# A change to a kernel

A Trainium2 kernel in Tile. Each change is traced through the code before it is run; then its result is given, and at the end why.

## The inputs

From the reference program:

~~~python
D_MODEL = 1024
BATCH = 1
SEQ = 256
DEPTH = 1
HEAD_DIM = 64
A_HEADS = 6
IDX_HEADS = 8
IDX_DIM = 64
A_TOPK_MAX = 256
A_Q_BLOCK = 128
B_SLOTS = 4
B_PATTERNS = ((128, 1), (512, 4), (2048, 16))
B_GROUPS = 3
B_PAD = 2048
B_Q_BLOCK = 64
C_HEADS = 6
C_BLOCK = 256
C_TOPK = 3
C_Q_CHUNK = 32
N_BUCKETS = 32
MAX_DISTANCE = 2048
N_BIAS_HEADS = A_HEADS + B_GROUPS * B_SLOTS + C_HEADS
D_FF = 4 * D_MODEL
PLE_DIM = 256
N_BRANCH = 3
ALPHA = (2 * DEPTH) ** 0.25
BETA = (8 * DEPTH) ** -0.25
LN_EPS = 1e-5
NEG = -1e30
IN_WIDTHS = (
    A_HEADS * HEAD_DIM, HEAD_DIM, HEAD_DIM,
    IDX_HEADS * IDX_DIM, IDX_DIM, IDX_HEADS,
    B_GROUPS * B_SLOTS * HEAD_DIM, B_SLOTS * HEAD_DIM, B_SLOTS * HEAD_DIM,
    C_HEADS * HEAD_DIM, C_HEADS * HEAD_DIM, C_HEADS * HEAD_DIM,
)
D_IN = sum(IN_WIDTHS)
SPLIT_POINTS = tuple(int(c) for c in np.cumsum(IN_WIDTHS)[:-1])
kernel_name = "hybrid_dsa_dilated_moba_deepnorm"
_drawn_inputs = setup_inputs
def setup_inputs(seed: int = 0) -> dict:
    key = jax.random.key(seed)
    ks = jax.random.split(key, 20)
    def nrm(k, shape, fan_in, gain=1.0):
        return jax.random.normal(k, shape, jnp.float32) * (gain * fan_in ** -0.5)
    def small(k, shape, s=0.02):
        return jax.random.normal(k, shape, jnp.float32) * s
    a_w = A_HEADS * HEAD_DIM
    b_w = B_SLOTS * HEAD_DIM
    c_w = C_HEADS * HEAD_DIM
    return {
        "x": jax.random.normal(ks[0], (BATCH, SEQ, D_MODEL), jnp.float32),
        "p": jax.random.normal(ks[1], (DEPTH, BATCH, SEQ, PLE_DIM), jnp.float32),
        "w_in": nrm(ks[2], (DEPTH, D_MODEL, D_IN), D_MODEL),
        "w_gate": nrm(ks[3], (DEPTH, D_MODEL, N_BRANCH * D_MODEL), D_MODEL),
        "w_br_a": nrm(ks[4], (DEPTH, a_w, D_MODEL), a_w, BETA),
        "w_br_b": nrm(ks[5], (DEPTH, b_w, D_MODEL), b_w, BETA),
        "w_br_c": nrm(ks[6], (DEPTH, c_w, D_MODEL), c_w, BETA),
        "w_out": nrm(ks[7], (DEPTH, D_MODEL, D_MODEL), D_MODEL, BETA),
        "ln1_g": 1.0 + small(ks[8], (DEPTH, D_MODEL)),
        "ln1_b": small(ks[9], (DEPTH, D_MODEL)),
        "w_up": nrm(ks[10], (DEPTH, D_MODEL, D_FF), D_MODEL, BETA),
        "w_down": nrm(ks[11], (DEPTH, D_FF, D_MODEL), D_FF, BETA),
        "w_ple_gate": nrm(ks[12], (DEPTH, D_MODEL, D_MODEL), D_MODEL),
        "w_ple": nrm(ks[13], (DEPTH, PLE_DIM, D_MODEL), PLE_DIM, BETA),
        "ln2_g": 1.0 + small(ks[14], (DEPTH, D_MODEL)),
        "ln2_b": small(ks[15], (DEPTH, D_MODEL)),
        "rel_bias": small(ks[16], (N_BUCKETS, N_BIAS_HEADS), 0.1),
    }
def setup_inputs(seed=0):
    import zlib
    import numpy as np
    out = dict(_drawn_inputs(seed))
    spreads = {}
    factors = {'ln1_g': 23.368,
     'ln1_b': 22.182,
     'ln2_g': 23.767,
     'ln2_b': 23.732,
     'rel_bias': 8.0,
     'p': 3.133,
     'w_ple_gate': 4.668,
     'w_ple': 3.118}
    for name, (base, spread) in spreads.items():
        noise = np.random.default_rng([zlib.crc32(name.encode()), seed]).standard_normal(out[name].shape)
        drawn = base * np.exp(spread * noise) if base else spread * noise
        out[name] = __import__('jax').numpy.asarray(drawn.astype(out[name].dtype))
    for name, factor in factors.items():
        out[name] = (out[name] * factor).astype(out[name].dtype)
    return out
~~~

## The kernel

This version passes the check below.

~~~python
import math
from contextlib import ExitStack
import numpy as np
import concourse.bass as bass
import concourse.tile as tile
from concourse import mybir
from concourse._compat import with_exitstack
F32 = mybir.dt.float32
F32R = mybir.dt.float32r
ALU = mybir.AluOpType
AF = mybir.ActivationFunctionType
AX = mybir.AxisListType
PSUM = bass.MemoryType.PSUM
DRAM = bass.MemoryType.DRAM
D = 1024
S = 256
KT = D // 128
DH = 64
N_BUCKETS = 32
MAX_DISTANCE = 2048
N_BIAS = 24
TOPK = 64
ALPHA = 2.0 ** 0.25
EPS = 1e-5
NEG = -1e30
GONE = -3e38
N_U = 384
AQ, AK, AV, IQ, IK, IW, BQ, BK, BV, CQ, CK, CV = (
    0, 384, 448, 512, 1024, 1088, 1096, 1864, 2120, 2376, 2760, 3144)
AHEAD = 4
FIRST = 4
DV = 640
EARLY = 6
TASKS = ("4 va 5 g 6 7 g 8 g g 9 g 10 11 g 12 g g vb g 13 14 g g 15 16 g g 17 18 g g "
         "19 g c 20 g c g c 21 g c g c g c g g g c c a a a a o o o o").split()
class Apart:
    def __init__(self, t, at):
        self.t, self.at = t, at
    def __getitem__(self, key):
        o = self.at[key[1].start // 128]
        return self.t[:, o:o + 128]
    def runs(self, a, b):
        i, end = a // 128, b // 128
        while i < end:
            j = i + 1
            while j < end and self.at[j] - self.at[j - 1] == self.at[i + 1] - self.at[i]:
                j += 1
            yield 128 * i, 128 * j
            i = j
    def view(self, a, b):
        i, n = a // 128, (b - a) // 128
        step = self.at[i + 1] - self.at[i] if n > 1 else 128
        t = self.t[:, self.at[i]:self.at[i] + n * step]
        return t.rearrange("p (k c) -> p k c", c=step)[:, :, 0:128]
def blocks(t, a, b):
    return (t.view(a, b) if isinstance(t, Apart) else
            t[:, a:b].rearrange("p (k c) -> p k c", c=128))
class Weights:
    def __init__(self, tc, raw, part):
        self.tc, self.nc = tc, tc.nc
        self.raw, self.part = raw, part
        self.units, self.done, self.parts, self.after = [], 0, {}, ()
        self.subs, self.copies, self.loads = [], [], []
    def add(self, src, n, hi=None, lo=None, stage=None, by="v", urgent=0, at=(0, 0)):
        i = len(self.units)
        self.units.append((src, n, hi, lo, stage, by, urgent, at))
        return i
    def _split(self, u):
        nc = self.nc
        src, n, hi, lo, r, by, _, at = self.units[u]
        if callable(src):
            r = src()
        elif r is None:
            r = self.raw.tile([128, 1024], F32, name="raw", tag="raw")[:, :n]
        if not callable(src):
            self.loads.append(nc.sync.dma_start(r, src).ins)
        if hi is None:
            hi = self.part.tile([128, 1088], F32R, name="whi", tag="whi")
            lo = self.part.tile([128, 1216], F32R, name="wlo", tag="wlo")
            hi, lo = (t[:, o:o + n] if isinstance(o, int) else Apart(t, o)
                      for t, o in zip((hi, lo), at))
        for a, b in hi.runs(0, n) if isinstance(hi, Apart) else ():
            i = nc.scalar.copy(blocks(hi, a, b), blocks(r, a, b))
        if not isinstance(hi, Apart):
            i = nc.scalar.copy(hi, r)
        self.copies.append(i.ins)
        if by == "d":
            nc.scalar.mul(lo, r, -1.0)
            self.subs.append(nc.gpsimd.dma_start(lo, r, accum_op=ALU.add).ins)
            self.parts[u] = (hi, lo)
            return
        c = n if by == "v" else by * n // 1024
        for e, c0, c1 in ((nc.vector, 0, c), (nc.gpsimd, c, n)):
            if not isinstance(lo, Apart):
                if c0 < c1:
                    x = slice(c0, c1)
                    i = e.tensor_tensor(lo[:, x], r[:, x], hi[:, x].bitcast(F32),
                                        op=ALU.subtract)
                continue
            for x in lo.runs(c0, c1):
                i = e.tensor_tensor(blocks(lo, *x), blocks(r, *x), blocks(hi, *x).bitcast(F32),
                                    op=ALU.subtract)
        self.subs.append(i.ins)
        self.parts[u] = (hi, lo)
    def get(self, i, ahead=AHEAD):
        while self.done <= min(i + ahead, len(self.units) - 1):
            with ExitStack() as held:
                held.enter_context(self.tc.high_priority(offset=self.units[self.done][6]))
                ins = self.after
                if self.units[self.done][2] is not None:
                    ins = (*ins, self.copies[-1], self.subs[-1])
                for x in ins:
                    held.enter_context(self.tc.issue_after(x))
                self._split(self.done)
            self.done += 1
        return self.parts.pop(i)
@with_exitstack
def hybrid_layer(ctx: ExitStack, tc: tile.TileContext, x0, xn, pT, wqk, wva, wvb, wg, wbc, wba,
                 wout, wup, wdn, wpg, wple, lnrow, rel, gone, out):
    nc = tc.nc
    pe, act, dve, pool = nc.tensor, nc.scalar, nc.vector, nc.gpsimd
    keep = ctx.enter_context(tc.tile_pool(name="keep", bufs=1))
    raw = ctx.enter_context(tc.tile_pool(name="raw", bufs=5))
    part = ctx.enter_context(tc.tile_pool(name="part", bufs=5))
    queries = ctx.enter_context(ExitStack())
    qpool = queries.enter_context(tc.tile_pool(name="q", bufs=8))
    dram = ctx.enter_context(tc.tile_pool(name="dr", bufs=1, space=DRAM))
    mm = ctx.enter_context(tc.tile_pool(name="mm", bufs=3, space=PSUM))
    banks = ctx.enter_context(tc.tile_pool(name="banks", bufs=1, space=PSUM))
    W = Weights(tc, raw, part)
    def turns(ids):
        while True:
            for i in ids:
                yield banks.tile([128, 512], F32, name=f"b{i}", tag=f"b{i}")
    ps_s, ps_t, ps_v, ps_a = turns((0, 1, 2)), turns((3,)), turns((4,)), turns((0, 1, 3, 2, 4))
    ident = keep.tile([128, 128], F32, name="ident")
    pool.memset(ident, 0.0)
    eye = pool.affine_select(ident, ident, pattern=[[-1, 128]], compare_op=ALU.not_equal, fill=1.0,
                             base=0, channel_multiplier=1)
    half = keep.tile([128, 1], F32, name="half")
    warm = keep.tile([128, 1], F32, name="warm")
    ph = keep.tile([128, 2, S], F32R, name="ph")
    pl = keep.tile([128, 2, S], F32R, name="pl")
    pool.memset(half, -0.5)
    with tc.high_priority(offset=1000):
        act.activation(warm, half, AF.Exp)
    t = banks.tile([128, 512], F32, name="b4", tag="b4")
    for _ in range(13):
        pe.transpose(t[:, 0:128], ident, ident)
    pin = tc.keep_in_program_order
    def prod(ps, a, b, first, last, hold=False, more=False, low=2):
        terms = [(0, 0), (0, 1)]
        terms.insert(low, (1, 0))
        for n, (x, y) in enumerate(terms):
            i = pe.matmul(ps, lhsT=a[x], rhs=b[y], start=first and n == 0, stop=last and n == 2,
                          skip_group_check=more)
            if hold and n == 0:
                pin(i)
        return i
    def wide(t, cs):
        h, o = cs.start // 512 * 512, cs.start % 512 // 2
        t = t[:, h:h + 512].rearrange("p (a c) -> p c a", a=2)
        return t[:, o:o + (cs.stop - cs.start) // 2]
    def pairs(ps):
        return ps.rearrange("p (c a) -> p c a", a=2)
    def inturn(t):
        return t.rearrange("p (a c) -> p c a", a=2)
    def order(ps):
        return ps.rearrange("p (c a) -> p a c", a=2)
    def halves(t):
        return t.rearrange("p (a c) -> p a c", a=2)
    def gemm(ps, units, xs, k=0, ahead=AHEAD):
        for u in units:
            hi, lo = W.get(u, ahead)
            for o in range(0, hi.shape[1], 128):
                prod(pairs(ps), (hi[:, o:o + 128], lo[:, o:o + 128]), xs[k], k == 0, k == len(xs) - 1,
                     low=TURN["g"][k])
                k += 1
    mid = ctx.enter_context(ExitStack())
    pm = mid.enter_context(tc.tile_pool(name="pm", bufs=1))
    one = ctx.enter_context(ExitStack())
    right = lambda n, b: one.enter_context(tc.tile_pool(name=n, bufs=b, side="right"))
    p1, k1, kp = (right(n, b) for n, b in (("p1", 1), ("k1", 2), ("kp", 3)))
    xh = p1.tile([128, KT, S], F32R, name="xh")
    xl = p1.tile([128, KT, S], F32R, name="xl")
    xs = [(inturn(xh[:, k]), inturn(xl[:, k])) for k in range(KT)]
    n_u = [0]
    G = pm.tile([128, 24, S], F32, name="G")
    early = G.rearrange("p i s -> p (i s)").rearrange("p (u c) -> p u c", c=1024)
    def add(*a, at=(0, 0), by=DV):
        i = n_u[0]
        n_u[0] += 1
        stage = early[:, i - 5] if 5 <= i < 5 + EARLY else None
        return W.add(*a, by=by if i < 58 or by == "d" else "v", at=at, stage=stage)
    LOW = {"g": (8, 168, 328, 488, 648, 776, 904, 1032), "c": (40, 200, 360, 520, 648),
           "a": (40, 200, 360, 520, 680, 840)}
    TURN = {"g": (0, 2, 1, 2, 2, 0, 1, 2), "c": (2, 0, 2, 1, 2), "a": (2, 1, 2, 2, 2, 0)}
    u_q = [[] for _ in range(FIRST)]
    u_g, u_bc, u_ba, u_out = [], [], [], []
    for t in TASKS:
        if t == "va":
            u_va = [add(wva[i], 656) for i in range(4)]
        elif t == "vb":
            u_vb = [add(wvb[i], 768, at=(56, 56)) for i in range(4)]
        elif t in "gcao":
            u, w, n = {"g": (u_g, wg, 1024), "c": (u_bc, wbc, 640), "a": (u_ba, wba, 768),
                       "o": (u_out, wout, 1024)}[t]
            u.append([add(w[len(u)], n, at=(40, LOW[t]) if t in LOW else (0, 0),
                          by=615 if t == "c" else DV)])
        else:
            u_q.append([add(wqk[int(t) - FIRST], 1024, at=(40, LOW["g"]))])
    def toeplitz(h0, step):
        t = tp.tile([128, 3, 256], F32, name="T", tag="T")
        for i in range(3):
            nc.sync.dma_start(t[:, i], bass.AP(
                tensor=tabd.tensor, offset=tabd.offset + (h0 + i * step) * N_U + 1,
                ap=[[1, 128], [1, 256]]))
        return t
    def natural(t, i, a, b):
        return t[:, i, 256 - b:256 - a][:, ::-1]
    pts = [p1.tile([128, 3, 2, 128], F32R, name=f"pt{i}") for i in range(2)]
    idx = p1.tile([128, 384], F32, name="idx")
    am = p1.tile([128, 384], F32, name="am")
    V = p1.tile([128, 2, 11, 128], F32R, name="V")
    iw = p1.tile([128, 2, 8], F32, name="iw")
    relt = pm.tile([128, 56], F32, name="gap")[0:N_BIAS, 0:N_BUCKETS]
    tab = am[0:N_BIAS]
    with tc.issue_after(eye.ins):
        pool.dma_start(relt, rel)
    far = idx[0:N_BIAS, 128:384]
    b = _buckets()
    ends = np.nonzero(np.diff(b, append=-1))[0] + 1
    with tc.issue_after(pool.tensor_copy(far[:, 0:16], relt[:, 0:16]).ins):
        pool.dma_start(tab, gone)
    for k, (n0, n1) in enumerate(zip(ends[15:-1], ends[16:])):
        pool.tensor_copy(far[:, n0:n1], relt[:, 16 + k:17 + k].to_broadcast([N_BIAS, n1 - n0]))
    pool.tensor_tensor(tab[:, 128:384], tab[:, 128:384], far, op=ALU.subtract)
    tabd = dram.tile([N_BIAS, N_U], F32, name="tabd")
    pool.dma_start(tabd, tab)
    pool.memset(idx, 0.0)
    pool.affine_select(idx[:, 0:128], idx[:, 0:128], pattern=[[-1, 128]], compare_op=ALU.is_ge,
                       fill=NEG, base=0, channel_multiplier=1)
    pool.affine_select(idx[:, 128:384], idx[:, 128:384], pattern=[[-1, 256]],
                       compare_op=ALU.is_ge, fill=NEG, base=128, channel_multiplier=1)
    QC = (slice(0, 128), slice(128, 384))
    def mmbank(shape):
        t = mm.tile([128, 512], F32, name="mm", tag="mm")
        return t[:, 0:256] if shape == 256 else t
    last = [None, None]
    banks_first = [False]
    def freed(*ins):
        if banks_first[0]:
            W.after = tuple(i.ins for i in ins)
        return ins[0].ins
    def q_pair(ps, scale=-0.125):
        q = qpool.tile([128, 2, S], F32R, name="q", tag="q")
        hi, lo, ps = halves(q[:, 0]), halves(q[:, 1]), order(ps)
        i = (act.mul(hi, ps, scale),
             dve.scalar_tensor_tensor(lo, ps, scale, hi.bitcast(F32), op0=ALU.mult,
                                      op1=ALU.subtract))
        freed(*i)
        last[:] = (x.ins for x in i)
        return q
    def k_pair(a, b=None):
        k = (kp if b is None else k1).tile([128, 2, S], F32R, name="k", tag="k")
        for d, ps in ((slice(0, 128), a),) if b is None else ((slice(0, 64), a),
                                                             (slice(64, 128), b)):
            hi, lo, ps = halves(k[d, 0]), halves(k[d, 1]), order(ps)
            freed(act.copy(hi, ps), dve.tensor_tensor(lo, ps, hi.bitcast(F32), op=ALU.subtract))
        return k
    n_g, n_c = [0], [0]
    def fill(what):
        for w in what:
            if w == "g":
                ps = mmbank(256)
                gemm(ps, u_g[n_g[0]], xs)
                freed(act.activation(halves(G[:, n_g[0]]), order(ps), AF.Tanh, scale=0.5))
                n_g[0] += 1
                continue
            f = n_c[0]
            n_c[0] += 1
            hi, lo = W.get(u_bc[f][0])
            ps = mmbank(512).rearrange("p (i s) -> p i s", i=2)
            for i, (k0, k1) in enumerate(((3, 5), (5, 8))):
                for k in range(k0, k1):
                    c = slice((k - 3) * 128, (k - 2) * 128)
                    prod(pairs(ps[:, i]), (hi[:, c], lo[:, c]),
                         (inturn(op[:, k, 0]), inturn(op[:, k, 1])), k == k0,
                         k == k1 - 1, low=TURN["c"][k - 3])
            g = G[:, 3 * f + 1:3 * f + 3]
            g, ps = ([halves(g[:, i]) for i in range(2)], [order(ps[:, i]) for i in range(2)])
            for i, o in ((1, ps[1]), (0, g[0])):
                dve.scalar_tensor_tensor(o, g[i], 1.0, ps[i], op0=ALU.add, op1=ALU.mult)
            freed(dve.tensor_tensor(g[0], g[0], ps[1], op=ALU.add))
    def feat(f, ahead=AHEAD):
        ps = mmbank(256)
        gemm(ps, u_q[f], xs, ahead=ahead)
        if f > 8:
            next(side, None)
        return ps
    def logits(k, *qs, hs=(1, 0)):
        ss = [next(ps_s if n < 3 else ps_t)[:, 0:384] for n in range(2 * len(qs))]
        with tc.high_priority(offset=500):
            for n, q in enumerate(qs):
                for b in ((0, 1), (1, 0))[n]:
                    c = slice(b * 128, (b + 1) * 128)
                    for i, (x, y) in enumerate(((1, 0), (0, 0), (0, 1))):
                        for h in hs:
                            d = slice(64 * h, 64 * h + 64)
                            m = pe.matmul(ss[2 * n + h][:, QC[b]], lhsT=q[d, x, c],
                                          rhs=k[d, y, 0:128 * (b + 1)], start=i == 0, stop=i == 2)
                            if b or n or i or h != hs[0]:
                                tc.keep_in_program_order(m)
        return ss
    op = pm.tile([128, 8, 2, S], F32R, name="op")
    def values(units, n, h0, heads, withiw):
        pss = [mmbank(512) for _ in range(2)]
        done = []
        for i in range(4):
            hi, lo = W.get(units[i], AHEAD - (i == 3))
            for j in range(2):
                k = 2 * i + j
                c = slice(j * n, (j + 1) * n)
                for b in range(2):
                    t = slice(b * 128, (b + 1) * 128)
                    done.append(prod(pairs(pss[b][:, :n]), (xh[:, k, t], xl[:, k, t]),
                                     (inturn(hi[:, c]), inturn(lo[:, c])),
                                     k == 0, k == KT - 1).ins)
        v_out(pss, n, h0, heads, withiw)
        return done
    def v_out(pss, n, h0, heads, withiw):
        for b in range(2):
            src = pss[b][:, :heads * DH].rearrange("p (h d) -> p h d", d=DH)
            if withiw:
                act.copy(iw[:, b], pss[b][:, heads * DH:n])
            freed(act.copy(V[:, b, h0:h0 + heads, 0:DH], src),
                  dve.tensor_tensor(V[:, b, h0:h0 + heads, DH:128], src,
                                    V[:, b, h0:h0 + heads, 0:DH].bitcast(F32), op=ALU.subtract))
    n_pt = [0]
    def attend(P, vh, o, h):
        pt = pts[n_pt[0] % 2]
        n_pt[0] += 1
        t = next(ps_t)[:, 0:384]
        for i in range(3):
            pe.transpose(t[:, 128 * i:128 * i + 128], P[:, 128 * i:128 * i + 128], ident)
        x = t.rearrange("p (b c q) -> p b q c", b=3, q=2)
        hi, lo = (pt[:, :, y].rearrange("p b (q c) -> p b q c", q=2) for y in range(2))
        act.copy(hi, x)
        dve.tensor_tensor(lo, x, hi.bitcast(F32), op=ALU.subtract)
        v = next(ps_v)
        for i, (b0, b1) in enumerate(((0, 2), (2, 3))):
            pe.matmul(v[:, 256 * i:].rearrange("p (m c q) -> p m c q", c=64, q=2), lhsT=V[:, i, vh],
                      rhs=pt[:, b0:b1].rearrange("p b a (q c) -> p (b a) c q", q=2),
                      start=i == 0, stop=i == 1)
        v = v.rearrange("p (b a t) -> p b a t", b=2, a=2)
        x = wk2.tile([64, 2, 2, 128], F32, name="ov", tag="ov")
        act.copy(x, v[64:128])
        dve.tensor_tensor(x, v[0:64], x, op=ALU.add)
        dve.tensor_tensor(o[64 * h:64 * h + 64].rearrange("p (b t) -> p b t", b=2), x[:, :, 0],
                          x[:, :, 1], op=ALU.add)
    def pair_out(o, kt):
        act.copy(op[:, kt, 0], o)
        dve.tensor_tensor(op[:, kt, 1], o, op[:, kt, 0].bitcast(F32), op=ALU.subtract)
    def scale_rows(P, den):
        r = sm.tile([128, 2], F32, name="r", tag="r")
        dve.reciprocal(r, den)
        for b in range(2):
            act.mul(P[:, QC[b]], P[:, QC[b]], r[:, b:b + 1])
    def head(s, t0, t1, vh, o, h):
        e = wk.tile([128, 384], F32, name="e", tag="e")
        mx = sm.tile([128, 2], F32, name="mx", tag="mx")
        den = sm.tile([128, 2], F32, name="den", tag="den")
        for b, t in enumerate((t0, t1)):
            dve.tensor_tensor_reduce(e[:, QC[b]], s[h][:, QC[b]], t, op0=ALU.add, op1=ALU.min,
                                     scale=1.0, scalar=-GONE, accum_out=mx[:, b:b + 1])
        for b in range(2):
            act.activation(e[:, QC[b]], e[:, QC[b]], AF.Exp, bias=mx[:, b:b + 1], scale=-1.0,
                           accum_out=den[:, b:b + 1])
        scale_rows(e, den)
        attend(e, vh, o, h)
    def slots(qs, k, Ts, vh, o, adds, two):
        es = [wk2.tile([128, 3, 384], F32, name="eb", tag="eb") for _ in range(2)]
        mxs = [sm.tile([128, 2, 3], F32, name="mxb", tag="mxb") for _ in range(2)]
        for g in range(3):
            if two and g == 0:
                s = logits(k, qs[1], qs[0])
                s, ss = s[2:], s[:2]
            else:
                s = ss if two and g == 1 else logits(k, qs[g])
            for h in range(2):
                for b, t in enumerate((natural(Ts[h], g, 128, 256), natural(Ts[h], g, 0, 256))):
                    dve.tensor_tensor_reduce(es[h][:, g, QC[b]], s[h][:, QC[b]], t, op0=ALU.add,
                                             op1=ALU.min, scale=1.0, scalar=-GONE,
                                             accum_out=mxs[h][:, b, g:g + 1])
        for h in range(2):
            e = es[h]
            m = sm.tile([128, 2], F32, name="mx", tag="mx")
            den = sm.tile([128, 2], F32, name="den", tag="den")
            dve.tensor_reduce(m, mxs[h], axis=AX.X, op=ALU.min)
            for b in range(2):
                act.activation(e[:, :, QC[b]], e[:, :, QC[b]], AF.Exp, bias=m[:, b:b + 1],
                               scale=-1.0, accum_out=den[:, b:b + 1])
            adds.tensor_tensor(e[:, 0], e[:, 0], e[:, 1], op=ALU.add)
            adds.tensor_tensor(e[:, 0], e[:, 0], e[:, 2], op=ALU.add)
            scale_rows(e[:, 0], den)
            attend(e[:, 0], vh + h, o, h)
    with ExitStack() as begin:
        st = begin.enter_context(tc.tile_pool(name="st", bufs=1, side="right"))
        sh = st.tile([128, KT, FIRST * 128], F32R, name="sh")
        st.tile([128, 32], F32, name="gap")
        sl = st.tile([128, KT, FIRST * 128], F32R, name="sl")
        st.tile([128, 16], F32, name="pad")
        g0 = G.rearrange("p i s -> p (i s)").rearrange("p (k c) -> p k c", k=KT)
        cut = [((0, 384), (384, 768)) if k == 0 else ((0, 768),) for k in range(KT)]
        with tc.high_priority(offset=1000):
            for k in range(KT):
                for i, (a, b) in enumerate(cut[k]):
                    e = nc.scalar if i else nc.sync
                    e.dma_start(g0[:, k, a:b], x0[k, :, a:b])
            for k in range(KT):
                act.copy(xh[:, k], g0[:, k, 0:S])
                for a, b in cut[k]:
                    a = max(a, S)
                    act.copy(sh[:, k, a - S:b - S], g0[:, k, a:b])
                dve.tensor_tensor(xl[:, k], g0[:, k, 0:S], xh[:, k].bitcast(F32), op=ALU.subtract)
                dve.tensor_tensor(sl[:, k], g0[:, k, S:], sh[:, k].bitcast(F32), op=ALU.subtract)
        first = [next(ps_s if f < 3 else ps_t)[:, 0:S] for f in range(FIRST)]
        for k in range(KT):
            for i, (w, x) in enumerate(((sh, xh), (sh, xl), (sl, xh))):
                for f in range(FIRST):
                    pe.matmul(pairs(first[f]), lhsT=w[:, k, 128 * f:128 * f + 128],
                              rhs=inturn(x[:, k]),
                              start=k == i == 0, stop=k == KT - 1 and i == 2)
        iq = [q_pair(ps, 0.125) for ps in first]
    tp, wk, wk2, sm = (right(n, b) for n, b in (("tp", 3), ("wk", 3), ("wk2", 2), ("sm", 6)))
    ps = feat(4)
    kI, kA = k_pair(ps[0:64], ps[0:64]), k_pair(ps[64:128], ps[64:128])
    done = values(u_va, 328, 0, 5, True)
    def visit(j, s):
        r = wk2.tile([128, 768], F32, name="ri", tag="eb")
        r = r.rearrange("p (h k) -> p h k", h=2)
        for h in range(2):
            with tc.issue_after(W.copies[10]) if j == 3 else ExitStack():
                act.activation(r[:, h], s[h], AF.Relu)
            n = 2 * j + h
            dve.scalar_tensor_tensor(idx[:, QC[1]], r[:, h, QC[1]], iw[:, 1, n:n + 1],
                                     idx[:, QC[1]], op0=ALU.mult, op1=ALU.add)
            act.mul(r[:, h, QC[0]], r[:, h, QC[0]], iw[:, 0, n:n + 1])
            pool.tensor_tensor(idx[:, QC[0]], idx[:, QC[0]], r[:, h, QC[0]], op=ALU.add)
        yield
    for j in range(4):
        if j % 2:
            s = s[2:]
        else:
            with tc.issue_after(done[14]):
                s = logits(kI, iq[j], iq[j + 1], hs=((1, 0), (0, 1))[j // 2])
        rows = visit(j, s)
        if j < 3:
            for _ in rows:
                pass
    def topk():
        for r in range(TOPK // 8):
            with tc.issue_after(last[1]):
                for b in range(2):
                    m8 = sm.tile([128, 8], F32, name="m8", tag="m8")
                    dve.max(m8, idx[:, QC[b]])
                    dve.match_replace(idx[:, QC[b]], in_to_replace=m8, in_values=idx[:, QC[b]],
                                      imm_value=GONE)
            yield
        dve.tensor_scalar(am, idx, -2e38, -NEG, op0=ALU.is_gt, op1=ALU.mult)
    side = topk()
    def opair():
        return wk2.tile([128, S], F32, name="o", tag="o")
    for j in range(2):
        ps = feat(5 + 4 * j, AHEAD - 1)
        k = k_pair(ps)
        fill("g")
        if j == 0:
            for _ in rows:
                pass
        qs = []
        for g in range(3):
            qs.append(q_pair(feat(6 + 4 * j + g)))
            if g:
                fill("g")
        o = opair()
        with tc.issue_after(W.loads[13]):
            Ts = [toeplitz(6 + 2 * j + h, 4) for h in range(2)]
        slots(qs, k, Ts, 1 + 2 * j, o, (pool, dve)[j], j == 0)
        pair_out(o, 3 + j)
        banks_first[0] = True
        fill("g")
    pr = tp.tile([128, 3, 256], F32, name="T", tag="T")[:, 0:2]
    nc.sync.dma_start(pr, pT)
    act.copy(ph, pr)
    dve.tensor_tensor(pl, pr, ph.bitcast(F32), op=ALU.subtract)
    values(u_vb, 384, 5, 6, False)
    fill("g")
    for j in range(3):
        ps = feat(13 + 2 * j)
        k = k_pair(ps)
        q = q_pair(feat(14 + 2 * j))
        s = logits(k, q)
        o = opair()
        for h in range(2):
            n = 2 * j + h
            if n % 3 == 0:
                T = toeplitz(18 + n, 1)
            head(s, natural(T, n % 3, 128, 256), natural(T, n % 3, 0, 256), 5 + n, o, h)
            fill("g")
        pair_out(o, 5 + j)
    for _ in side:
        pass
    T = None
    q = q_pair(feat(19))
    for j in range(3):
        s = logits(kA, q)
        o = opair()
        for h in range(2):
            n = 2 * j + h
            if n % 3 == 0:
                T = toeplitz(n, 1)
            ta = wk.tile([128, 384], F32, name="ta", tag="ta")
            with tc.issue_after(W.subs[-3]):
                pool.tensor_tensor(ta[:, 0:128], natural(T, n % 3, 128, 256), am[:, 0:128],
                                   op=ALU.add)
                pool.tensor_tensor(ta[:, 128:384], natural(T, n % 3, 0, 256), am[:, 128:384],
                                   op=ALU.add)
            head(s, ta[:, 0:128], ta[:, 128:384], 0, o, h)
            if h and j < 2:
                q = q_pair(feat(20 + j))
            fill("gc")
        pair_out(o, j)
    fill("gggcc")
    W.after = ()
    one.close()
    p2 = ctx.enter_context(tc.tile_pool(name="p2", bufs=1, side="right", reuse_waits="tile"))
    store = p2.tile([128, 14080], F32R, name="store")
    rows1 = p2.tile([128, 2, D], F32, name="rows1")
    p2.tile([128, 256], F32, name="gap")
    X = p2.tile([128, 2, D], F32, name="X", tag="X")
    PL = p2.tile([128, 2, D], F32, name="PL", tag="PL")
    p2.tile([128, 72], F32, name="pad")
    def row_load(t, i, e=act):
        e.dma_start(t, lnrow[i:i + 2].rearrange("r d -> (r d)").partition_broadcast(128)
                    .rearrange("p (r d) -> p r d", r=2))
    with tc.issue_after(W.loads[-1]):
        row_load(rows1, 0, nc.sync)
    wo = store[:, 0:8192].rearrange("p (k a c) -> p k a c", k=4, a=2)
    u_out = [u[0] for u in u_out]
    u_out += [add(wout[4 + i], 1024, wo[:, i, 0], wo[:, i, 1]) for i in range(4)]
    u_ple = [add(wple[i], 1024) for i in range(2)]
    u_pg = [add(wpg[i], 1024) for i in range(8)]
    UP = 64, 80
    u_up = [[add(wup[i], 1024, at=UP)] for i in range(32)]
    H = (slice(0, 512), slice(512, 1024))
    class Wide:
        def __init__(self, units, stat, cut=(H, H)):
            self.units, self.stat, self.cut, self.ws = units, stat, cut, {}
            self.acc = [[next(ps_a) for _ in H] for _ in range(2)]
        def get(self, k, ahead=AHEAD):
            if k not in self.ws:
                self.ws[k] = W.get(self.units[k], ahead)
        def go(self, acc, k, b, cs, first, last, hold=False, more=False):
            hi, lo = self.ws[k]
            prod(pairs(acc), self.stat(k, b), (wide(hi, cs), wide(lo, cs)), k == first, k == last,
                 hold, more)
        def step(self, k, ahead=AHEAD, bs=(0, 1), last=None, whole=None):
            self.get(k, ahead)
            for b in bs:
                for c, cs in enumerate(H):
                    end = (whole or len(self.units)) if cs in self.cut[b] else last
                    self.go(self.acc[b][c], k, b, cs, 0, end - 1)
        def finish(self, ks, done, spare):
            for k in ks:
                self.ws[k] = W.get(self.units[k], min(AHEAD, ks[-1] - k + spare))
            for b in range(2):
                for c, cs in enumerate(self.cut[b]):
                    whole = cs in H
                    acc = self.acc[b][c] if whole else mmbank(256)
                    for k in ks:
                        self.go(acc, k, b, cs, 0 if whole else ks[0], ks[-1])
                    done(b, c, acc)
    T2 = (slice(0, 128), slice(128, 256))
    mt, made = [], []
    def merge(p):
        hi, lo = W.get(u_ba[p][0])
        ps = mmbank(512).rearrange("p (f s) -> p f s", f=2)
        for f in range(2):
            for k in range(3):
                c = slice((3 * f + k) * 128, (3 * f + k + 1) * 128)
                prod(pairs(ps[:, f]), (hi[:, c], lo[:, c]),
                     (inturn(op[:, k, 0]), inturn(op[:, k, 1])), k == 0, k == 2,
                     low=TURN["a"][3 * f + k])
        g6 = G[:, 6 * p:6 * p + 6].rearrange("p (f i) s -> p f i s", f=2)
        g = g6[:, :, 0]
        for f in range(2):
            o = halves(g[:, f])
            dve.scalar_tensor_tensor(o, o, 1.0, order(ps[:, f]), op0=ALU.add, op1=ALU.mult)
        dve.tensor_tensor(g, g, g6[:, :, 1], op=ALU.add)
        for f in range(2):
            o = 8192 + 512 * (2 * p + f)
            m = store[:, o:o + 512].rearrange("p (a s) -> p a s", a=2)
            i = (act.mul(m[:, 0], g[:, f], 0.5),
                 dve.scalar_tensor_tensor(m[:, 1], g[:, f], 0.5, m[:, 0].bitcast(F32),
                                          op0=ALU.mult, op1=ALU.subtract))
            mt.append(m)
            made.append([x.ins for x in i])
    outp = Wide(u_out, lambda k, b: (mt[k][:, 0, T2[b]], mt[k][:, 1, T2[b]]))
    for p in range(4):
        merge(p)
    for k in range(4):
        W.after = made[5] if k == 3 else made[3][1:]
        outp.step(k)
    W.after = ()
    mid.close()
    queries.close()
    p3 = ctx.enter_context(tc.tile_pool(name="p3", bufs=1, reuse_waits="tile"))
    w2 = ctx.enter_context(tc.tile_pool(name="w2", bufs=2, reuse_waits="tile"))
    s2 = ctx.enter_context(tc.tile_pool(name="s2", bufs=4, reuse_waits="tile"))
    more = p3.tile([128, 4096], F32R, name="more")
    Y = p3.tile([128, 2, D], F32, name="Y")
    x1 = p3.tile([128, 2, KT, 2, 128], F32R, name="x1", tag="x1")
    with tc.issue_after(W.loads[-1]):
        nc.sync.dma_start(X, xn)
    st = {}
    def stats(y, b, c, n):
        if c == 0:
            st[b] = s2.tile([128, 3, 6], F32, name="st", tag="st")
        pin(dve.bn_stats(st[b][:, c], y))
        if c < n - 1:
            return None
        mv = s2.tile([128, 2], F32, name="mv", tag="mv")
        rs = s2.tile([128, 1], F32, name="rs", tag="rs")
        pin(dve.bn_aggr(mv, st[b][:, 0:n]))
        pin(dve.tensor_scalar(rs, mv[:, 1:2], EPS, None, op0=ALU.add))
        pool.tensor_tensor(rs, rs, half, op=ALU.pow)
        return mv, rs
    def norm1(dst, y, mr, rows, cs):
        return dve.scalar_tensor_tensor(dst, y, mr[0][:, 0:1], rows[:, 0, cs], op0=ALU.subtract,
                                        op1=ALU.mult)
    def norm2(dst, mr, rows, cs, src=None):
        return dve.scalar_tensor_tensor(dst, dst if src is None else src, mr[1], rows[:, 1, cs], op0=ALU.mult,
                                        op1=ALU.add)
    mr, pt = {}, {}
    def n1(b, c):
        pin(norm1(Y[:, b, H[c]], Y[:, b, H[c]], mr[b], rows1, H[c]))
    def n2(b, c):
        return pin(norm2(Y[:, b, H[c]], mr[b], rows1, H[c]))
    def ln1(b, c, acc):
        y = Y[:, b, H[c]]
        pin(dve.scalar_tensor_tensor(y, X[:, b, H[c]], ALPHA, acc, op0=ALU.mult, op1=ALU.add))
        if (b, c) == (1, 0):
            n2(0, 0)
        mr[b] = stats(y, b, c, 2)
        if (b, c) == (0, 1):
            n1(0, 0)
    def turn(b, c, ps):
        pt[b, c] = ps = ps.rearrange("p (k t) -> p k t", t=128)
        for k in range(4):
            pin(pe.transpose(ps[:, k], Y[:, b, (4 * c + k) * 128:(4 * c + k + 1) * 128], ident))
        return act.copy(x1[:, b, 4 * c:4 * c + 4, 0], ps)
    def low(b, c):
        k = slice(4 * c, 4 * c + 4)
        return pin(dve.tensor_tensor(x1[:, b, k, 1], pt[b, c], x1[:, b, k, 0].bitcast(F32),
                                     op=ALU.subtract))
    outp.finish((4, 5, 6, 7), ln1, 5)
    wp = [W.get(u, 0) for u in u_ple]
    for i in range(4):
        if i == 3:
            turn(0, 0, next(ps_a))
            low(0, 0)
        b, cs = i // 2, H[i % 2]
        t = slice(b * 128, (b + 1) * 128)
        ps = mmbank(512)
        for k in range(2):
            prod(pairs(ps), (ph[:, k, t], pl[:, k, t]), (wide(wp[k][0], cs), wide(wp[k][1], cs)),
                 k == 0, k == 1, True)
        act.mul(PL[:, b, cs], ps, 0.5)
    def ple(b, c, acc):
        sg = w2.tile([128, D], F32, name="sg", tag="a8")[:, 0:512]
        act.activation(sg, acc, AF.Tanh, scale=0.5)
        p = PL[:, b, H[c]]
        dve.scalar_tensor_tensor(p, sg, 1.0, p, op0=ALU.add, op1=ALU.mult)
        dve.scalar_tensor_tensor(acc, Y[:, b, H[c]], ALPHA, p, op0=ALU.mult, op1=ALU.add)
    pg = Wide(u_pg, lambda k, b: (x1[:, b, k, 0], x1[:, b, k, 1]))
    def gate(k, b, c):
        pg.get(k, 0)
        pg.go(pg.acc[b][c], k, b, H[c], 0, 7, True)
    def split(k, *after):
        W.after = after
        pg.get(k, 0)
    n1(1, 0)
    n2(1, 0)
    n1(0, 1)
    gate(0, 0, 0)
    gate(0, 0, 1)
    gate(1, 0, 0)
    i0 = turn(1, 0, mmbank(512))
    i1 = low(1, 0)
    gate(1, 0, 1)
    split(2, i1.ins)
    def some(k, b, c, terms):
        for x, y in terms:
            pin(pe.matmul(pairs(pg.acc[b][c]), lhsT=pg.stat(k, b)[x], rhs=wide(pg.ws[k][y], H[c]),
                          start=False, stop=False))
    for c in range(2):
        some(2, 0, c, ((0, 0), (1, 0)))
    for k in range(2):
        for c in range(2):
            gate(k, 1, c)
    n2(0, 1)
    n1(1, 1)
    i1 = n2(1, 1)
    split(3, i1.ins)
    split(4, i1.ins)
    for c in range(2):
        some(2, 0, c, ((0, 1),))
    for c in range(2):
        gate(2, 1, c)
    i0 = [turn(b, 1, mmbank(512)) for b in range(2)]
    i1 = [low(b, 1) for b in range(2)]
    W.after = i0[1].ins, i1[1].ins
    pg.get(5)
    W.after = ()
    for k in range(3, 8):
        pg.step(k)
    for b in range(2):
        for c in range(2):
            ple(b, c, pg.acc[b][c])
    SEQ = ((0, 1), 2, 3, 6, (4, 5), 7, (8, 9), 10, (11, 12), 13, (14, 15), 16, (17, 18), 19,
           (20, 21), 22, 23, 24, 25)
    LATE = range(26, 32)
    PAIRS = [k for k in SEQ if isinstance(k, tuple)]
    hT, at, room = {}, 0, 0
    for k in (*SEQ, *LATE):
        i = PAIRS.index(k) if k in PAIRS else -1
        n = 512 if i < 0 else 1792
        if i in (0, 1):
            t = p2.tile([128, 2048], F32R, name=("X", "PL")[i], tag=("X", "PL")[i])[:, 0:n]
        elif i in (2, 3) or k == 2:
            t = more[:, room:room + n]
            room += n
        else:
            t = store[:, at:at + n]
            at += n
        hT[k] = t.rearrange("p (a c) -> p a c", a=2)
    assert at <= 14080 and room <= 4096
    wr, wt = {}, {}
    def load(i):
        wr[i] = r = xr[:, i % 2] if i else p3.tile([128, 2, D], F32, name="rows", tag="rows")
        k1, k2 = PAIRS[i]
        nc.sync.dma_start(r[:, 0], wdn[k1])
        for h in range(2):
            nc.sync.dma_start(r[:, 1, H[h]], wdn[k2, :, H[1 - h]])
    def form(i):
        t = p3.tile([128, 2, D], F32, name="rows", tag="rows") if i % 2 else Y
        wt[i] = t = t.rearrange("p b d -> p (b d)")
        r = wr[i].rearrange("p b d -> p (b d)")
        yield dve.tensor_tensor(t[:, 0:1024], r[:, 512:1536], r[:, 0:1024], op=ALU.subtract)
        yield dve.tensor_tensor(r[:, 512:1024], r[:, 1024:1536], t[:, 0:512], op=ALU.subtract)
        yield dve.tensor_tensor(t[:, 1024:1536], r[:, 1536:2048], r[:, 512:1024],
                                op=ALU.subtract)
    def last_part(i):
        if 0 < i < len(PAIRS) - 2:
            later.append(i + 2)
        return wt[i][:, 1024:1536]
    later = []
    u_dn, steps = {}, {}
    for k in (*SEQ, *LATE):
        if k in PAIRS:
            i = PAIRS.index(k)
            u_dn[k] = [add(f, n) for f, n in (
                (lambda i=i: wr[i][:, 1], 1024), (lambda i=i: wt[i][:, 0:1024], 1024),
                (lambda i=i: wr[i][:, 0], 1024), (lambda i=i: last_part(i), 512))]
        elif k < 30:
            u_dn[k] = [add(wdn[k], 1024, by="d" if k in (26, 27) else DV)]
    for i in range(1, len(PAIRS)):
        behind = u_dn[PAIRS[i - 1]][1:] if i > 1 else u_dn[2] + u_dn[3] + u_dn[6]
        for n, u in enumerate(behind):
            steps[u] = i, n
    going = {}
    def relu2(dst, ps):
        dve.tensor_reduce(dst, ps.rearrange("p a t b -> p b t a"), axis=AX.X, op=ALU.add)
        act.activation(dst, dst, AF.Relu)
        act.activation(dst, dst, AF.Square)
    half_of = {k: p for p in PAIRS for k in p}
    a8 = spare = None
    for f in range(32):
        if f == 16:
            with tc.issue_after(W.loads[-1]):
                load(0)
            with tc.issue_after(W.subs[-1]):
                for _ in form(0):
                    pass
        ps = mmbank(512).rearrange("p (a t b) -> p a t b", a=2, b=2)
        hi, lo = W.get(u_up[f][0])
        cs = [slice(k * 128, (k + 1) * 128) for k in range(KT)]
        for k, c in enumerate(cs):
            pe.matmul(ps, lhsT=hi[:, c], rhs=x1[:, :, k].rearrange("p b a t -> p a t b"),
                      start=k == 0, stop=False)
        for k, c in enumerate(cs):
            pe.matmul(ps[:, 0], lhsT=lo[:, c], rhs=x1[:, :, k, 0].rearrange("p b t -> p t b"),
                      start=False, stop=k == KT - 1)
        if f not in half_of:
            spare = f % 2 == 0
            q = (p3.tile([128, 2, 128], F32, name="q1", tag="q1") if spare else
                 w2.tile([128, 8, 128], F32, name="a8", tag="a8")[:, 0:2])
            relu2(q, ps)
            q = q.rearrange("p b t -> p (b t)")
            act.copy(hT[f][:, 0], q)
            dve.tensor_tensor(hT[f][:, 1], q, hT[f][:, 0].bitcast(F32), op=ALU.subtract)
            continue
        j = half_of[f].index(f)
        if j == 0:
            a8 = w2.tile([128, 8, 128], F32, name="a8", tag="a8")
        relu2(a8[:, 2 * j:2 * j + 2], ps)
        if j == 0:
            continue
        a21, a11, a22, a12, *sums = (a8[:, j] for j in range(8))
        pool.tensor_tensor(sums[0], a21, a22, op=ALU.add)
        pool.tensor_tensor(sums[1], sums[0], a11, op=ALU.subtract)
        pool.tensor_tensor(sums[2], a11, a21, op=ALU.subtract)
        pool.tensor_tensor(sums[3], a12, sums[1], op=ALU.subtract)
        h = hT[half_of[f]]
        q = a8[:, 1:8].rearrange("p j t -> p (j t)")
        act.copy(h[:, 0], q)
        dve.tensor_tensor(h[:, 1], q, h[:, 0].bitcast(F32), op=ALU.subtract)
    xr = p3.tile([128, 2, 2, D], F32, name="xr", tag="x1")
    for i in (1, 2):
        load(i)
    P = {2: pg.acc[1][0], 3: pg.acc[1][1], 4: pg.acc[0][0], 8: pg.acc[0][1], 7: next(ps_a)}
    P.update((i, mmbank(512)) for i in (5, 1, 6))
    fresh = {1, 5, 6, 7}
    def onto(i, a, b, end=False):
        prod(pairs(P[i]), a, b, i in fresh, end, more=True)
        fresh.discard(i)
    def weights(u):
        n = W.done
        w = W.get(u, min(AHEAD, u_dn[25][0] - u))
        while later:
            load(later.pop(0))
        for n in range(n, W.done):
            if n in steps:
                with tc.issue_after(W.subs[n]):
                    next(going.setdefault(steps[n][0], form(steps[n][0])))
        return w
    def plain(k, w, ids, end=False):
        for i in ids:
            b, c = {2: (1, 0), 3: (1, 1), 4: (0, 0), 8: (0, 1)}[i]
            t, cs = slice(128 * b, 128 * b + 128), H[c]
            onto(i, (hT[k][:, 0, t], hT[k][:, 1, t]), (wide(w[0], cs), wide(w[1], cs)), end)
    TERMS = ((2, 2, 1), (3, 6, 0)), ((7, 5, 1), (5, 3, 0)), ((1, 0, 0), (6, 4, 1)), ((4, 1, 0),)
    for k in SEQ[:-2]:
        if k not in PAIRS:
            plain(k, weights(u_dn[k][0]), (4, 8, 3, 2) if k == 23 else (3, 2, 4, 8), k == 23)
            continue
        for u, terms in zip(u_dn[k], TERMS):
            hi, lo = weights(u)
            for i, a, c in terms:
                a = slice(128 * a, 128 * a + 128)
                onto(i, (hT[k][:, 0, a], hT[k][:, 1, a]), (wide(hi, H[c]), wide(lo, H[c])),
                     k == PAIRS[-1] and i in (1, 5, 6, 7))
    def plus(o, a, b):
        return dve.tensor_tensor(o, a, b, op=ALU.add).ins
    rows2 = p3.tile([128, 2, D], F32, name="rows", tag="rows")
    row_load(rows2, 2)
    p1, p5, v2, v3 = (Y[:, i // 2, H[i % 2]] for i in range(4))
    v = w2.tile([128, D], F32, name="a8", tag="a8")
    v4, v35 = (v[:, h] for h in H)
    act.copy(p1, P[1])
    act.copy(p5, P[5])
    plus(v2, P[6], p1)
    plus(v3, P[7], v2)
    summed = plus(P[4], P[4], v3)
    plus(v35, v3, p5)
    plus(P[8], P[8], v35)
    plus(v4, v2, p5)
    w24 = [W.get(u_dn[k][0], 25 - k) for k in (24, 25)]
    for k, w in zip((24, 25), w24):
        plain(k, w, (3, 2), k == 25)
    plus(P[2], P[2], p1)
    CUT = H, (H[0], slice(512, 768), slice(768, 1024))
    ends = [mmbank(256) for _ in CUT[1][1:]]
    for i, acc in enumerate(ends):
        c = slice(256 * i, 256 * i + 256)
        plus(acc, P[3][:, c], v4[:, c])
    for i in (4, 8):
        for k, w in zip((24, 25), w24):
            plain(k, w, (i,))
    def ln2(b, c, acc):
        cs = CUT[b][c]
        mr = stats(acc, b, c, len(CUT[b]))
        if c < len(CUT[b]) - 1:
            return
        rows = out[b * 128:(b + 1) * 128]
        parts = list(zip(CUT[b], accs[b]))
        for h, p in parts[1:2] + parts[0:1] + parts[2:]:
            norm1(p, p, mr, rows2, h)
        if b:
            h, p = parts.pop(1)
            act.mul(X[:, 1, h], p, mr[1])
            pool.tensor_tensor(X[:, 1, h], X[:, 1, h], rows2[:, 1, h], op=ALU.add)
            nc.scalar.dma_start(rows[:, h], X[:, 1, h])
        for h, p in parts:
            norm2(X[:, b, h], mr, rows2, h, p)
            nc.sync.dma_start(rows[:, h], X[:, b, h])
    xw = p3.tile([128, 2, 2, D], F32R, name="xw", tag="x1")
    for i in range(2):
        u_dn[30 + i] = [add(wdn[30 + i], 1024, xw[:, i, 0], xw[:, i, 1])]
    X = p2.tile([128, 2, D], F32, name="X", tag="X")
    W.after = summed,
    ws = {k: W.get(u_dn[k][0], min(AHEAD, 31 - k)) for k in LATE}
    accs = (P[4], P[8]), (P[2], *ends)
    for b in range(2):
        t = slice(128 * b, 128 * b + 128)
        for c, cs in enumerate(CUT[b]):
            for k in LATE:
                hi, lo = ws[k]
                prod(pairs(accs[b][c]), (hT[k][:, 0, t], hT[k][:, 1, t]), (wide(hi, cs), wide(lo, cs)),
                     False, k == 31, more=True)
            ln2(b, c, accs[b][c])
def _buckets():
    n = np.arange(S)
    nf = np.maximum(n, 1).astype(np.float32)
    half = N_BUCKETS // 2
    large = half + (np.log(nf / np.float32(half)) / np.float32(math.log(MAX_DISTANCE / half))
                    * np.float32(N_BUCKETS - half)).astype(np.int32)
    return np.where(n < half, n, np.minimum(large, N_BUCKETS - 1))
def _gone():
    t = np.zeros((N_BIAS, N_U), np.float32)
    d = np.arange(N_U) - 128
    t[:, d < 0] = -NEG
    for g, (win, dil) in enumerate(((128, 1), (512, 4), (2048, 16))):
        t[6 + 4 * g:10 + 4 * g, (d < 0) | (d > win) | (d % dil != 0)] = -NEG
    return t
def _cols(w, cols):
    w = w[:, cols]
    n = w.shape[1] // 128
    kt = w.shape[0] // 128
    return w.reshape(kt, 128, n, 128).transpose(2, 1, 0, 3).reshape(n, 128, kt * 128)
def _layout(x, p, w_in, w_gate, w_br_a, w_br_b, w_br_c, w_out, ln1_g, ln1_b, w_up, w_down,
            w_ple_gate, w_ple, ln2_g, ln2_b, rel_bias):
    x = x[0]
    w_in = w_in[0]
    ar = lambda o, n: np.arange(o, o + n)
    pair = lambda base, j: ar(base + 128 * j, 128)
    iq = np.concatenate([pair(IQ, j) for j in range(4)])
    feats = []
    feats.append(np.concatenate([ar(IK, 64), ar(AK, 64)]))
    for j in range(2):
        feats.append(pair(BK, j))
        feats += [ar(BQ + g * 256 + j * 128, 128) for g in range(3)]
    for j in range(3):
        feats += [pair(CK, j), pair(CQ, j)]
    feats += [pair(AQ, j) for j in range(3)]
    va = np.concatenate([ar(AV, 64), ar(BV, 256), ar(IW, 8)])
    vb = ar(CV, 384)
    def turns(w, n=512):
        m = len(w)
        return w.reshape(m, -1, n // 2, 2).transpose(0, 1, 3, 2).reshape(m, -1)
    def moving(w, j):
        n = w.shape[1]
        w = turns(w, n)
        kt = w.shape[0] // 128
        return w.reshape(kt // j, j, 128, n).transpose(0, 2, 1, 3).reshape(kt // j, 128, j * n)
    gate = np.concatenate([ar(b * D + f * 128, 128) for f in range(8) for b in range(3)])
    br = np.concatenate([w_br_a[0], w_br_b[0], w_br_c[0]], axis=0)
    br = _cols(br, np.arange(D))
    arrays = {
        "x0": np.concatenate([x.T.reshape(KT, 128, S), w_in[:, iq].reshape(KT, 128, 512)], axis=2),
        "xn": x.reshape(2, 128, D).transpose(1, 0, 2),
        "pT": p[0, 0].T.reshape(2, 128, S).transpose(1, 0, 2),
        "wqk": _cols(w_in, np.concatenate(feats)),
        "wva": moving(w_in[:, va], 2),
        "wvb": moving(w_in[:, vb], 2),
        "wg": _cols(w_gate[0], gate),
        "wbc": br[:, :, 384:],
        "wba": br[:, :, :384].reshape(4, 2, 128, 384).transpose(0, 2, 1, 3).reshape(4, 128, 768),
        "wout": turns(w_out[0]).reshape(8, 128, D),
        "wup": _cols(w_up[0], np.arange(4 * D)),
        "wdn": turns(w_down[0]).reshape(32, 128, D),
        "wpg": turns(w_ple_gate[0]).reshape(8, 128, D),
        "wple": turns(w_ple[0]).reshape(2, 128, D),
        "lnrow": np.stack([ln1_g[0], ln1_b[0], ln2_g[0], ln2_b[0]]),
        "rel": rel_bias.T,
        "gone": _gone(),
    }
    return {n: np.ascontiguousarray(a) for n, a in arrays.items()}
def kernel(**inputs):
    import concourse.bacc as bacc
    from concourse.bass_utils import run_bass_kernel_spmd
    laid = _layout(**{n: np.asarray(a) for n, a in inputs.items()})
    nc = bacc.Bacc("TRN2", target_bir_lowering=False, num_devices=1)
    arrays, args = {}, []
    for n, a in laid.items():
        arrays[f"in_{n}_dram"] = a
        args.append(nc.dram_tensor(f"in_{n}_dram", a.shape, F32, kind="ExternalInput").ap())
    args.append(nc.dram_tensor("out_0_dram", (S, D), F32, kind="ExternalOutput").ap())
    with tile.TileContext(nc, schedule_with_timeline_sim=True) as tc:
        hybrid_layer(tc, *args)
    r = run_bass_kernel_spmd(nc, [arrays], core_ids=[0])
    return np.asarray(r.results[0]["out_0_dram"]).reshape(1, S, D)
~~~

## The check

Each version is built for the chip and then run in the instruction-level simulator with its race detector on. The run must end, and the outputs must be finite and agree with the reference within bounds. A version can fail by a data race, a semaphore race, a deadlock, NaN or inf, wrong values, a read of memory that it has not written, or a refusal by the build. The simulator fills memory that was never written with NaN and refuses most reads of bytes that still belong to an earlier tile. Tile gives a tile its slot at its first write; tiles of one tag take their slots in the order in which the code first writes them, while other ready work may be reordered; a deadlock over slots is found when the kernel is built. The race detector takes semaphore waits and drains, with what follows from them, as order. Queue order serves between TensorE's matmuls and transposes, except in the row-tile case below; on another engine it does not order a compute instruction's write after an earlier compute instruction's read, whatever the distance. It also counts as data races, when nothing orders them, two engines on one PSUM bank and 32-partition quadrant, reads included; two matmuls from different row tiles of one tiling mode into one bank and quadrant; and two Pool instructions in which different Q7 cores both read or both write the same 16 partitions, the cores being counted from each operand's start partition. A wait on an engine's compute instruction covers its earlier compute instructions. Most reads of SBUF or PSUM bytes last written under another tensor's name are refused, padding included.

## Change 1, to the kernel above

~~~diff
--- before.py
+++ after.py
@@ -536,7 +536,7 @@
     one.close()
     p2 = ctx.enter_context(tc.tile_pool(name="p2", bufs=1, side="right", reuse_waits="tile"))
     store = p2.tile([128, 14080], F32R, name="store")
-    rows1 = p2.tile([128, 2, D], F32, name="rows1")
+    rows1 = p2.tile([128, 2, D], F32, name="rows1", tag="rows1")
     p2.tile([128, 256], F32, name="gap")
     X = p2.tile([128, 2, D], F32, name="X", tag="X")
     PL = p2.tile([128, 2, D], F32, name="PL", tag="PL")
@@ -728,8 +728,8 @@
     for b in range(2):
         for c in range(2):
             ple(b, c, pg.acc[b][c])
-    SEQ = ((0, 1), 2, 3, 6, (4, 5), 7, (8, 9), 10, (11, 12), 13, (14, 15), 16, (17, 18), 19,
-           (20, 21), 22, 23, 24, 25)
+    SEQ = ((0, 1), 2, (3, 4), 5, (6, 7), 8, (9, 10), 11, (12, 13), 14, (15, 16), 17, (18, 19), 20,
+           (21, 22), 23, 24, 25)
     LATE = range(26, 32)
     PAIRS = [k for k in SEQ if isinstance(k, tuple)]
     hT, at, room = {}, 0, 0
@@ -738,6 +738,8 @@
         n = 512 if i < 0 else 1792
         if i in (0, 1):
             t = p2.tile([128, 2048], F32R, name=("X", "PL")[i], tag=("X", "PL")[i])[:, 0:n]
+        elif i == 4:
+            t = p2.tile([128, 2048], F32R, name="rows1", tag="rows1")[:, 0:n]
         elif i in (2, 3) or k == 2:
             t = more[:, room:room + n]
             room += n
@@ -770,13 +772,13 @@
     for k in (*SEQ, *LATE):
         if k in PAIRS:
             i = PAIRS.index(k)
-            u_dn[k] = [add(f, n) for f, n in (
-                (lambda i=i: wr[i][:, 1], 1024), (lambda i=i: wt[i][:, 0:1024], 1024),
-                (lambda i=i: wr[i][:, 0], 1024), (lambda i=i: last_part(i), 512))]
+            u_dn[k] = [add(f, n, by=by) for f, n, by in (
+                (lambda i=i: wr[i][:, 1], 1024, "d" if i else DV), (lambda i=i: wt[i][:, 0:1024], 1024, DV),
+                (lambda i=i: wr[i][:, 0], 1024, DV), (lambda i=i: last_part(i), 512, DV))]
         elif k < 30:
-            u_dn[k] = [add(wdn[k], 1024, by="d" if k in (26, 27) else DV)]
+            u_dn[k] = [add(wdn[k], 1024)]
     for i in range(1, len(PAIRS)):
-        behind = u_dn[PAIRS[i - 1]][1:] if i > 1 else u_dn[2] + u_dn[3] + u_dn[6]
+        behind = u_dn[PAIRS[i - 1]][1:] if i > 1 else u_dn[2] + u_dn[PAIRS[1]][0:2]
         for n, u in enumerate(behind):
             steps[u] = i, n
     going = {}
~~~

### Trace

1. The diff, hunk by hunk.
- `rows1` gets the explicit tag `"rows1"` in `p2`, so that slot can be reused.
- `SEQ` goes from seven pairs to eight: (0,1), (3,4), (6,7), (9,10), (12,13), (15,16), (18,19), (21,22). The singles are 2, 5, 8, 11, 14, 17, 20, 23, 24, 25.
- Pair 4, (12,13), stores its `hT` in a second tile of tag `rows1`, `[128, 2048]` F32R.
- Unit 0 of each pair with i > 0 is split with `by="d"`. Units 26 and 27 go back to the DVE subtract.
- The units that trigger `form(1)` become `u_dn[2] + u_dn[PAIRS[1]][0:2]`, recorded in the dict `steps`.

2. Space and coverage. Indices 0 to 25 each appear once. In `store`, pairs 5, 6 and 7 take 3 x 1792 = 5376 columns. The singles in `SEQ` plus `LATE` are 10 + 6 = 16, and k = 2 goes to `more`, leaving 15 x 512 = 7680. The total is 13056, under 14080. `more` takes 512 + 2 x 1792 = 4096, exactly what `room <= 4096` permits. Both asserts hold.

3. Does the new `rows1` tile fit and follow its readers? The old tile is 2 x 1024 x 4 = 8192 bytes per partition, and the new one 2048 x 4 = 8192. The old tile's last readers are `n1`/`n2` of LN1, written before the up projection. The new tile's first write is `act.copy(h[:, 0], q)` at f = 13. Tile makes that write wait for the old tile's release, and no old reader depends on f = 13. Its readers use columns 0:1792, all written by the two `h` writes.

4. The `"d"` units. `hi` is a copy of r, `lo` is -r written as F32R, and the Pool DMA adds r, leaving r - hi. The accumulate and the F32 to F32R cast are issued from GpSimd, the queue that the Trainium skill's DMA page requires for both. The source is `wr[i][:, 1]`, columns 1024:2048 of r. The second step of `form` writes only r 512:1024, so it does not overlap. The later `load(i + 2)` into the same half of `xr` is a tracked write after this read.

5. Number the down units: pair 0 is d0..d3, k = 2 is d4, pair (3,4) is d5..d8, k = 5 is d9, pair (6,7) is d10..d13. Now run the loop that fills `steps`.
- i = 1: `behind` = d4, d5, d6. So steps[d4] = (1,0), steps[d5] = (1,1), steps[d6] = (1,2).
- i = 2: `behind = u_dn[PAIRS[1]][1:]` = d6, d7, d8. So steps[d6] = (2,0), steps[d7] = (2,1), steps[d8] = (2,2).
The key d6 is assigned twice, and the second assignment replaces (1,2). Before the change the i = 1 keys were the units of 2, 3 and 6, all outside any pair, so no key collided.
- i = 3: `behind` = d11, d12, d13, disjoint. Later trips up to i = 7 are disjoint too.

6. Does anything else advance `form(1)`? The only uses of `form` are the complete loop over `form(0)` at f == 16 and `next(going.setdefault(steps[n][0], form(...)))`. The second advances generator 1 only for keys whose value starts with 1. After the overwrite those are d4 and d5, so it advances twice.

7. Run the calls. After `W.get(u_up[31][0])` with AHEAD 4, d0..d3 are split.
- `weights(d0)` splits d4, then runs `form(1)` up to its first yield: the new `rows` tile t gets columns 0:1024.
- `weights(d1)` splits d5 (`wr[1][:, 1]`), then the second yield writes r 512:1024.
- `weights(d2)` splits d6 (`wt[1][:, 0:1024]`, written). `steps[d6]` is (2,0), so `form(2)` starts, writing Y 0:1024.
- `weights(d3)` splits d7 (`wr[1][:, 0]`, both halves ready), then `form(2)` step 2.
- `weights(d4)`, for k = 2, splits d8. Its source is `last_part(1)`, which returns `wt[1][:, 1024:1536]`.
The statement `yield dve.tensor_tensor(t[:, 1024:1536], r[:, 1536:2048], r[:, 512:1024], ...)` of generator 1 lies after its second yield and is never executed.

8. What is in those bytes? `wt[1]` is a fresh tile of tag `rows` in `p3`, bufs 1, of which only columns 0:1024 have been written. Columns 1024:1536 of that slot were last written by `load(0)` through the previous `rows` tile. `_split(d8)` issues `nc.scalar.copy(hi, r)` and the subtract on this region. That reads bytes still belonging to the earlier tile, which the simulator refuses. No order of instructions can supply the missing write.

9. Could an earlier failure intervene, such as a Python error or slot deadlock? `wt[1]` exists before d6 is split, so no KeyError arises. The new `rows` tile waits for readers of `wr[0]` (d0 and d2 splits, `form(0)`), all written before it. `last_part` appends loads 3..7 for i = 1..5, and loads 1 and 2 are explicit, so all eight pairs are loaded. `form(3)` takes the next `rows` tile after d11, past the d6 and d8 readers. No cycle appears.

10. PSUM groups. `onto` sets `stop` for banks 1, 5, 6, 7 at `PAIRS[-1]` = (21,22), and k = 23 still follows as the last single of `SEQ[:-2]`, setting it for 4, 8, 3, 2 in their first phase. This is consistent with the new order.

11. Weighing. The lost third step of `form(1)` is certain on every schedule. The first consumer, the split of d8, reads a region of the tile that was never written and still holds the previous `rows` tile's data. Wrong values would follow only if that read were permitted. The forecast is a refused read of unwritten or stale tile memory.

Verdict before the run: it reads memory that it has not written, or goes out of bounds (chance of passing: 3 in 100).

### Result

The version read memory that it had not written, or went out of bounds.

~~~text
RuntimeError: Attempt to read data for sbuf tensor rows_4463 (id: 553) accessed memory that's potentially conflicting with
  - rows_3978 (line 753, id: 491)
~~~

## Trying a fix

Steps 5 to 8 found it: `rows_4463` is likely `wt[1]`, whose columns 1024:1536 stay unwritten; `rows_3978`, with line 753, is likely `wr[0]` beneath. A repair must give `form(1)` and `form(2)` three distinct keys each, before their consumers; the trigger list is the place.

~~~diff
--- before.py
+++ after.py
@@ -778,6 +778,7 @@
         elif k < 30:
             u_dn[k] = [add(wdn[k], 1024)]
+    opening = u_dn[2] + u_dn[PAIRS[1]] + u_dn[5]
     for i in range(1, len(PAIRS)):
-        behind = u_dn[PAIRS[i - 1]][1:] if i > 1 else u_dn[2] + u_dn[PAIRS[1]][0:2]
+        behind = u_dn[PAIRS[i - 1]][1:] if i > 2 else opening[3 * i - 3:3 * i]
         for n, u in enumerate(behind):
             steps[u] = i, n
~~~

`form(1)` now runs at d4, d5, d6 and `form(2)` at d7, d8, d9; d11 to d13 start `form(3)`, so no key repeats. The third write of `wt[1]` precedes the split of d8, and `wt[2]` is whole before d13. `Y` is free by d7, since d1 and d3 are split earlier. The remaining risks are the accumulating DMAs from `xr`, the rounding of an eighth pair and a hidden fault in slot order; passing is likelier than not. Chance of passing: 77 in 100.

The patched version passed the check.

The run bears out three triggers each for `form(1)`, which keeps d6, and `form(2)`, whose three are shifted; it was in the simulator, not on a chip. The patch cures the fault and keeps the change; `form(2)` starts one unit later, at d7. "must give `form(1)` and `form(2)` three distinct keys each" is too strong: d6 could carry both jobs if `steps` held a list of jobs for each unit (not run). `steps[u] = i, n` still overwrites silently, a place for an assertion.

## Why change 1 failed

The deciding rule is that the simulator refuses most reads of bytes that still belong to an earlier tile, this copy's among them; it comes from the check and shows in its message. Before the change, `u_dn[2] + u_dn[3] + u_dn[6]` shared no unit with pair (4, 5), so each assignment to `steps` kept its job.

A chip would be harmed too (not run): the missing combination feeds the `(4, 1, 0)` product, which would use raw `w_down` values of pair (0, 1) and put wrong sums in `P[4]`.

The trace in hindsight. Steps 5 to 8 decided it, and they hold. The totals 13056 and 4096 recount correctly, as do loads 3 to 7 for i = 1 to 5. The first run bears out the key collision. The pass of the patched version shows that the reused `rows1` tile, the `"d"` splits and the new pair order get through the check together, in the simulator only; no run tested any of them alone.

To carry over. When a table maps each trigger to one job and a change moves the triggers, list the keys of every trip and look for one assigned twice; then count how often each generator is advanced before its last output is read.
